# A change to a kernel

A Trainium2 kernel in Tile. Each change is traced through the code before it is run; then its result is given, and at the end why.

## The inputs

From the reference program:

~~~python
D_MODEL = 1024
BATCH = 1
SEQ = 128
DEPTH = 1
DEC_BATCH = 1
DEC_SEQ = 2048
PAST_LEN = 128
GRID_W = 64
W_BR = 512
N_BRANCH = 3
H_A = 4
DK = 128
DV = 128
CONV_K = 3
DELTA_CHUNK = 64
G_B = 4
CH_B = W_BR // G_B
CHUNK_B = 128
G_C = 4
CH_C = W_BR // G_C
N_IN = 3 * W_BR + 4 * H_A + 6 * W_BR + N_BRANCH * D_MODEL
EPS = 1e-6
kernel_name = 'hybrid_delta_sgu_fourier_flow_step'
_drawn_inputs = setup_inputs
def setup_inputs(seed: int = 0) -> dict:
    key = jax.random.key(seed)
    ks = jax.random.split(key, 24)
    nrm = lambda k, s: jax.random.normal(k, s, jnp.float32)
    dt = jnp.exp(jax.random.uniform(ks[8], (DEPTH, 2, H_A), jnp.float32) * (np.log(0.1) - np.log(0.001)) + np.log(0.001))
    return {
        'x_prompt': nrm(ks[0], (BATCH, SEQ, D_MODEL)),
        'x_sample': nrm(ks[1], (DEC_BATCH, DEC_SEQ, D_MODEL)),
        'state_delta': 0.5 * nrm(ks[2], (DEC_BATCH, DEPTH, 2, H_A, DK, DV)),
        'c': nrm(ks[3], (DEC_BATCH, D_MODEL)),
        'c_ctx': nrm(ks[4], (D_MODEL,)),
        'ln_g': 1.0 + 0.05 * nrm(ks[5], (DEPTH, D_MODEL)),
        'w_ada': 0.5 * D_MODEL ** -0.5 * nrm(ks[6], (DEPTH, D_MODEL, 3 * D_MODEL)),
        'b_ada': 0.02 * nrm(ks[7], (DEPTH, 3 * D_MODEL)),
        'w_in': D_MODEL ** -0.5 * nrm(ks[9], (DEPTH, D_MODEL, N_IN)),
        'conv_w': CONV_K ** -0.5 * nrm(ks[10], (DEPTH, CONV_K, 3 * W_BR)),
        'a_log': jnp.log(jax.random.uniform(ks[11], (DEPTH, 2, H_A), jnp.float32, 1.0, 16.0)),
        'dt_bias': dt + jnp.log(-jnp.expm1(-dt)),
        'o_norm_g': 1.0 + 0.05 * nrm(ks[12], (DEPTH, DV)),
        'sgu_norm_g': 1.0 + 0.05 * nrm(ks[13], (DEPTH, W_BR)),
        'w_spatial': CHUNK_B ** -0.5 * nrm(ks[14], (DEPTH, G_B, CHUNK_B, CHUNK_B)),
        'b_spatial': 1.0 + 0.02 * nrm(ks[15], (DEPTH, G_B, CHUNK_B)),
        'w_branch': W_BR ** -0.5 * nrm(ks[16], (DEPTH, N_BRANCH, W_BR, D_MODEL)),
        'w_out': D_MODEL ** -0.5 * nrm(ks[17], (DEPTH, D_MODEL, D_MODEL)),
        'final_g': 1.0 + 0.05 * nrm(ks[18], (D_MODEL,)),
    }
def setup_inputs(seed=0):
    import zlib
    import numpy as np
    out = dict(_drawn_inputs(seed))
    spreads = {}
    factors = {'state_delta': 4.312, 'o_norm_g': 8.0, 'sgu_norm_g': 8.0, 'b_spatial': 8.0}
    for name, (base, spread) in spreads.items():
        noise = np.random.default_rng([zlib.crc32(name.encode()), seed]).standard_normal(out[name].shape)
        drawn = base * np.exp(spread * noise) if base else spread * noise
        out[name] = __import__('jax').numpy.asarray(drawn.astype(out[name].dtype))
    for name, factor in factors.items():
        out[name] = (out[name] * factor).astype(out[name].dtype)
    return out
~~~

## The kernel

This version passes the check below. Parts that the changes do not touch are left out, as marked.

~~~python
import math
from contextlib import ExitStack
import numpy as np
import concourse.bass as bass
import concourse.tile as tile
from concourse import mybir
from concourse._compat import with_exitstack
F32 = mybir.dt.float32
F16 = mybir.dt.float16
I32 = mybir.dt.int32
BF16 = mybir.dt.bfloat16
AF = mybir.ActivationFunctionType
ALU = mybir.AluOpType
PSUM = bass.MemoryType.PSUM
DRAM = bass.MemoryType.DRAM
AX = mybir.AxisListType
P = 128
D = 1024
KT = 8
NS = 2048
NP = 128
NTOK = NS + NP
NCH = NTOK // P
H = 4
WB = 512
EPS = 1e-6
C_QKV, C_BD, C_ZA, C_U, C_V, C_ZB, C_XC, C_ZC, C_G = 0, 1536, 1552, 2064, 2576, 3088, 3600, 4112, 4624
QUOTA = 1.6
SCAN = 1.39
MT = 0.015
XB = 4
AD = (0, 2, 4, 6)
CQ = 545
FS = 4096.0
TBS = [(0, 512), (512, 512), (1024, 512), (1536, 512), (2048, 128)]
_CONSTS = [
# ... lines 37 to 41 left out
_COFF = {}
# ... lines 43 to 46 left out
_CW = _n
_CF = _COFF["dft2"][0]
# ... lines 49 to 84 left out
    def bd(ms):
        m = np.zeros((P, P))
        for n_, x in enumerate(ms):
            m[n_ * 32:(n_ + 1) * 32, n_ * 32:(n_ + 1) * 32] = x
        return m
# ... lines 90 to 98 left out
def hybrid_flow_kernel(ctx: ExitStack, tc: tile.TileContext, x_prompt, x_sample, state_delta, c, c_ctx, ln_g, w_ada,
# ... lines 100 to 102 left out
    V, A, G, PE, SY = nc.vector, nc.scalar, nc.gpsimd, nc.tensor, nc.sync
    uid, rot = [0], [0]
    def nm(s):
        uid[0] += 1
        return f"{s}_{uid[0]}"
    def pool(stack, name, bufs, **kw):
        return stack.enter_context(tc.tile_pool(name=name, bufs=bufs, **kw))
    def sb(pl, shape, tag, dt=F32, bufs=None):
        kw = {} if bufs is None else {"bufs": bufs}
        return pl.tile(list(shape), dt, tag=tag, name=nm(tag), **kw)
    cp = pool(ctx, "cp", 1)
    xnp = pool(ctx, "xnp", 1)
    wp = pool(ctx, "wp", 2)
# ... lines 116 to 121 left out
    def bank(pl, shape, tag="b"):
        if pl is ps_d:
            rot[0] += 1
            pl = ps_d[rot[0] % 3]
        return pl.tile(list(shape), F32, tag=tag, name=nm(tag))
    def dram(name, shape, dt=F32):
        return drp.tile(list(shape), dt, tag=name, name=name)
# ... lines 129 to 132 left out
    K = {n_: cst[:, a:b] for n_, (a, b) in _COFF.items() if b <= _CF}
# ... lines 134 to 138 left out
    def mm(out, l, r, start=True, stop=True):
        PE.matmul(out, l, r, start=start, stop=stop)
    def mm3(out, l, r):
        mm(out, l[0], r[0], True, False)
        mm(out, l[0], r[1], False, False)
        mm(out, l[1], r[0], False, True)
    def rsqrt(out, ss, mul, w):
        V.tensor_scalar(out, ss, mul, EPS, ALU.mult, ALU.add)
        G.tensor_tensor(out, out, mhalf.to_broadcast([P, w]), ALU.pow)
    def widened(ss, pl, tag):
        sb16 = sb(pl, [P, 1], tag + "b", BF16)
        V.tensor_copy(sb16, ss)
        return sb16
    def scales(ss, pl, tag, sb16=None):
        ps = bank(ps_x, [P, 1])
        mm(ps, ones16, widened(ss, pl, tag) if sb16 is None else sb16)
        t = sb(pl, [P, 4], tag)
        V.tensor_copy(t[:, 0:1], ps)
        h = t[:, 3:4].bitcast(I32)
        V.tensor_scalar(h, t[:, 0:1].bitcast(I32), 24, None, ALU.logical_shift_right)
        V.tensor_scalar(t[:, 1:2].bitcast(I32), h, -8388608.0, 204.0 * 8388608, ALU.mult, ALU.add)
        V.tensor_scalar(t[:, 2:3].bitcast(I32), h, 8388608.0, 50.0 * 8388608, ALU.mult, ALU.add)
        return t[:, 1:2], t[:, 2:3]
    def load_w(src, nkt, cols=P, hi=None, lo=None, tag="w", bufs=5):
        return convert(read_w(src, nkt, cols, tag), nkt, cols, hi, lo, tag, bufs)
    def read_w(src, nkt, cols=P, tag="w"):
        st = sb(wp, [P, nkt, cols], "wst" if cols == P else tag + "st", bufs=2 if cols == P else 1)
        SY.dma_start(st, src.rearrange("(k p) c -> p k c", p=P))
        return st
    def converting(w, st, nkt, cols=P, hi=None, lo=None, tag="w", bufs=5):
        wpool = bwp[0] if tag == "b" else wp
        if tag == "z":
# ... lines 171 to 174 left out
        w.hi = sb(wpool, [P, nkt, cols], tag + "hi", F16, bufs=bufs) if hi is None else hi
        w.lo = sb(wpool, [P, nkt, cols], tag + "lo", F16, bufs=bufs) if lo is None else lo
        ss = sb(wp, [P, 1], "wss", bufs=4)
        A.activation(w.lo, st, AF.Square, accum_out=ss)
# ... lines 179 to 187 left out
        w.inv = sb(wp, [P, 1], "winv", bufs=10)
        V.tensor_mul(w.inv, inv, isx)
        yield
        A.activation(w.hi, st, AF.Copy, scale=s)
        V.scalar_tensor_tensor(w.lo, st, s, w.hi, ALU.mult, ALU.subtract)
    def convert(st, nkt, *args, **kw):
        w = _W()
        for _ in converting(w, st, nkt, *args, **kw):
            pass
        return w
    xh = sb(xnp, [P, KT, NTOK], "xh", F16)
    xl = sb(xnp, [P, KT, NTOK], "xl", F16)
    def gemm_T(ps, w, c0, rh, rl, nkt=KT, start=True, stop=True):
        for k in range(nkt):
            mm(ps, w.hi[:, k, c0:c0 + P], rh[:, k, :], start and k == 0, False)
            mm(ps, w.hi[:, k, c0:c0 + P], rl[:, k, :], False, False)
            mm(ps, w.lo[:, k, c0:c0 + P], rh[:, k, :], False, stop and k == nkt - 1)
            if k % 2:
                pace.part(rh.shape[-1] / 400)
    def gemm_N(ps, lh, ll, w, c0, n, nkt=KT):
        for k in range(nkt):
            mm(ps, lh[:, k, :], w.hi[:, k, c0:c0 + n], k == 0, False)
            mm(ps, lh[:, k, :], w.lo[:, k, c0:c0 + n], False, False)
            mm(ps, ll[:, k, :], w.hi[:, k, c0:c0 + n], False, k == nkt - 1)
    w_in_, w_ada_, b_ada_ = w_in[0], w_ada[0], b_ada[0]
    xs_, xp_ = x_sample[0], x_prompt[0]
    def xrows(t0, n):
        return xs_[t0:t0 + n, :] if t0 < NS else xp_[t0 - NS:t0 - NS + n, :]
# ... lines 216 to 222 left out
        for db in range(KT):
# ... lines 224 to 228 left out
    def read_next():
        if len(wread) < min(len(wdone) - len(wsteps) + 2, len(wlist)):
            src, nkt, tag, bufs = wlist[len(wread)]
            wread.append(read_w(src, nkt))
    def begin():
        i = len(wdone)
        if i >= goal[0] or (wlist[i][2] == "b" and not bwp):
            return False
        if len(wread) == i:
            read_next()
        wdone.append(_W())
        wsteps.append(converting(wdone[i], wread[i], wlist[i][1], tag=wlist[i][2], bufs=wlist[i][3]))
        return True
    def weight_step():
        if wlate[0] > 0:
            wlate[0] -= 1
            if wlate[0] == 0:
                read_next()
        if wsteps or begin():
            if next(wsteps[0], 1):
                wsteps.pop(0)
                wlate[0] = 2
    def fetch(upto):
        goal[0] = max(goal[0], min(upto, len(wlist)))
    def getw(n=1, ahead=0):
        i = wnext[0]
        wnext[0] += n
        fetch(i + n)
        while len(wdone) - len(wsteps) < i + n:
            weight_step()
        fetch(i + n + ahead)
        r = wdone[i:i + n]
        return r[0] if n == 1 else r
    def ahead(n):
        fetch(wnext[0] + n)
    class Pace:
        def __init__(self):
            self.gen, self.acc, self.quota, self.fine, self.given = None, 0.0, 1.0, False, 0.0
        def start(self, gen, quota):
            self.gen, self.acc, self.quota = gen, 0.0, quota
        def part(self, us):
            if self.fine:
                self.given += us
                self.steps(us)
        def tick(self, us):
            weight_step()
            self.steps(us - self.given)
            self.given = 0.0
        def steps(self, us):
            self.acc += us
            while self.gen is not None and self.acc >= self.quota:
                self.acc -= self.quota
                if next(self.gen, 0) == 0:
                    self.gen = None
        def drain(self):
            while self.gen is not None:
                if next(self.gen, 0) == 0:
                    self.gen = None
# ... lines 287 to 298 left out
    NPRM = 65
    prm = sb(p0p, [NPRM, P], "prm", bufs=1)
    pc = sb(cp, [P, NPRM], "pc")
    def columns():
        SY.dma_start(prm[0:8, :], ln_g.rearrange("o (k p) -> (o k) p", p=P))
        SY.dma_start(prm[8:44, :], conv_w[0].rearrange("t (k p) -> (t k) p", p=P))
        SY.dma_start(prm[44:48, :], sgu_norm_g.rearrange("o (k p) -> (o k) p", p=P))
        SY.dma_start(prm[48:49, :], o_norm_g)
        SY.dma_start(prm[49:65, :], b_ada[0, 0:2 * D].rearrange("(k p) -> k p", p=P))
        pp = bank(ps_x, [P, NPRM])
        PE.transpose(pp, prm, ident[:NPRM, :NPRM])
        V.tensor_copy(pc, pp)
# ... lines 311 to 317 left out
    def ada_sum(acc, st, ks, fresh=True):
        for g in range(2):
            for i, k in enumerate(ks):
                if i == 0 and fresh:
                    V.tensor_scalar(acc[:, g, :], st[:, i, :], scT[:, k, g:g + 1], None, ALU.mult)
                else:
                    V.scalar_tensor_tensor(acc[:, g, :], st[:, i, :], scT[:, k, g:g + 1], acc[:, g, :], ALU.mult, ALU.add)
    pa = bank(ps_x, [P, 16, 2])
    xts = {}
    def load_x(t0, tn):
        xt = sb(p0p, [P, tn // P, D], "xt")
        SY.dma_start(xt, xrows(t0, tn).rearrange("(j p) d -> p j d", p=P))
        xts[t0] = xt
# ... lines 331 to 408 left out
    def h3(ap):
        return ap.rearrange("p (h x) -> p h x", h=H)
    LP = NTOK + 4
# ... lines 412 to 424 left out
    CN = _CW - _CF
    cf = sb(pool(cfs, "cfp", 1), [P, 2, CN], "cf", F16)
    def fourier_consts():
        for c0 in range(0, CN, WB):
            c1 = min(c0 + WB, CN)
            st = sb(ep, [P, c1 - c0], "st", bufs=3)
            SY.dma_start(st, consts[:, _CF + c0:_CF + c1])
            yield
            A.copy(cf[:, 0, c0:c1], st)
            V.tensor_tensor(cf[:, 1, c0:c1], st, cf[:, 0, c0:c1], ALU.subtract)
            yield
    v4s = ExitStack()
    v4p = pool(v4s, "v4p", 1)
    v4.extend(sb(v4p, [P, 4, KT, P], n_, F16) for n_ in ("v4hi", "v4lo"))
    a1 = ExitStack()
    a1p = pool(a1, "a1p", 2)
    def decays():
# ... lines 442 to 459 left out
        NH = 2 * NCH * H
# ... lines 461 to 466 left out
        al = sb(a1p, [P, 2, H], "al", bufs=1)
# ... lines 468 to 474 left out
        A.activation(e0, e0, AF.Exp, scale=-1.0)
# ... lines 476 to 490 left out
        HN = NH // 2
# ... lines 492 to 511 left out
        def rows_of(t):
            if t % 5 in (0, 1):
                row = sb(dq, [P, 2, WB], "dc", bufs=2)
            elif t % 5 == 2:
                row = sb(dx, [P, 1024], "E").rearrange("p (d x) -> p d x", d=2)
            else:
                if t % 5 == 3:
                    xb[0] = sb(dx, [P, 2048], "XB")
                row = xb[0][:, (t % 5 - 3) * 1024:(t % 5 - 2) * 1024].rearrange("p (d x) -> p d x", d=2)
            row = row.rearrange("p d (h i) -> p d h i", h=H)
            for d in range(2):
                SY.dma_start(row[:, d], gamR[d, t * H:(t + 1) * H, :].rearrange("h (o i) -> o h i", o=1).to_broadcast([P, H, P]))
            return row
        def flush(t, row):
            A.activation(row, row, AF.Exp)
            A.dma_start(decD[t], row.rearrange("p d h i -> p d (h i)"))
        xb = [None]
        ready = [rows_of(t) for t in range(3)]
        yield 1
        last = None
# ... lines 532 to 573 left out
    wsn = sb(ep, [P, WB], "st", bufs=3).rearrange("p (g q) -> p g q", g=4)
# ... lines 575 to 585 left out
    GROUPS = [[16], list(range(0, 4)), list(range(4, 8)), list(range(8, 12)), list(range(12, 16))]
# ... lines 587 to 589 left out
    def chunk_off(t):
        return t * P if t < 16 else NS + 2
    def bc(col, n):
        return col.rearrange("p (h o) -> p h o", o=1).to_broadcast([P, H, n])
    d2 = pool(dl, "dqc", 1, side="right")
    def rows(part, t):
        x = sb(d2, [P, H, P], "kq" if part else "qr", bufs=3 if part else 2)
        SY.dma_start(x, qkvD[part * 4:part * 4 + 4, :, chunk_off(t):chunk_off(t) + P].rearrange("h p t -> p h t"))
        return x
    owed = []
    def late(dst, src):
        if owed:
            SY.dma_start(*owed.pop())
        if dst is not None:
            owed.append((dst, src))
    def prep(g, ci, t, nxt, held):
# ... lines 606 to 608 left out
        def turned(part):
            ps = bank(ps_d, [P, WB])
            for h in range(H):
                PE.transpose(ps[:, hs(h)], cur[part][:, h, :], ident)
            return ps
        def norm(ps, i):
            sq = sb(dq, [P, WB], "sq")
            for h in range(H):
                A.activation(sq[:, hs(h)], ps[:, hs(h)], AF.Square, accum_out=ss[:, i, h:h + 1])
            V.tensor_scalar(ss[:, i, :], ss[:, i, :], EPS, None, ALU.add)
            G.tensor_tensor(ss[:, i, :], ss[:, i, :], mhalf.to_broadcast([P, H]), ALU.pow)
        def more(key, make):
            if nxt is not None:
                held[key] = make()
# ... lines 623 to 638 left out
        T = sb(d2, [P, 2, WB], "T", F16)
# ... lines 640 to 678 left out
    def decay_rows(t):
        dc = sb(dq, [P, 2, WB], "dc", bufs=2)
        SY.dma_start(dc, decD[t])
        return dc
    def base_inverse(g):
        nt = len(GROUPS[g])
        nb = 16 * nt
        XB = sb(dx, [P, 2048], "XB")
        X, tmp = XB[:, 0:1024], XB[:, 1024:2048]
        E = sb(dx, [P, 1024], "E")
# ... lines 689 to 694 left out
        for _ in range(8):
# ... lines 696 to 717 left out
    def zeroed(cols, tag):
        t = sb(dq, [P, cols], tag, F16)
        G.memset(t, 0.0)
        return t
    def level(d, t):
# ... lines 723 to 742 left out
        ES = Ef.rearrange("p (h b l w c) -> p h b l w c", h=H, b=4, l=2, w=2)
        wT, wR = 1 - d, d
        rows = lambda a, b: slice(64 * a + 32 * b, 64 * a + 32 * b + 32)
        first, second = slice(64 * a0, 64 * a0 + 64), slice(64 - 64 * a0, 128 - 64 * a0)
# ... lines 747 to 778 left out
        yield R16
        def negated(hi, lo, src):
            A.activation(hi, src, AF.Copy, scale=-1.0 / FS)
            V.scalar_tensor_tensor(lo, src, -1.0 / FS, hi, ALU.mult, ALU.subtract)
# ... lines 783 to 789 left out
        Q = q_hi[0]
# ... lines 791 to 794 left out
        A.activation(Qv[second, 0], ps[second], AF.Copy, scale=1.0 / FS)
# ... lines 796 to 804 left out
    def split(t_, src, scale=1.0):
        A.activation(t_[:, 0, :], src, AF.Copy, scale=scale)
        V.scalar_tensor_tensor(t_[:, 1, :], src, scale, t_[:, 0, :], ALU.mult, ALU.subtract)
# ... lines 808 to 829 left out
    def scan():
# ... lines 831 to 844 left out
        loaded = step_loads(0)
        lev = level(0, 16)
        R = next(lev)
        for _ in range(14):
# ... lines 849 to 857 left out
        for i_, (d, s_, t) in enumerate(order):
            if s_ == 0:
                S = S16 = None
# ... lines 861 to 932 left out
        for _ in att:
# ... lines 934 to 950 left out
        A.activation(of, o, AF.Square, accum_out=oss[0][:, t:t + 1])
# ... lines 952 to 977 left out
        for i_, (g, ci, t) in enumerate(seq):
# ... lines 979 to 999 left out
        for _ in scan():
# ... lines 1001 to 1005 left out
    def silu_unit(ti, w, by=None):
        t0, tn = TBS[ti]
        ps = bank(ps_mm, [P, tn])
        gemm_T(ps, w, 0, xh[:, :, t0:t0 + tn], xl[:, :, t0:t0 + tn])
        sg = sb(ep, [P, tn], "sg", bufs=4)
        with tc.high_priority():
            A.activation(sg, ps, AF.Sigmoid, scale=w.inv)
        with tc.high_priority():
            V.scalar_tensor_tensor(sg, ps, w.inv if by is None else by, sg, ALU.mult, ALU.mult)
        return sg
    def gate_unit(n, g, ti, w, src, sg=None, own=False):
        t0, tn = TBS[ti]
        if sg is None:
            own = True
            sg = silu_unit(ti, w)
        o = sb(ep, [P, tn], "st", bufs=3)
        G.tensor_tensor(o, sg, src, ALU.mult)
        A.activation(sg, o, AF.Square, accum_out=oss[n][:, g * 5 + ti:g * 5 + ti + 1])
        G.dma_start(obD[n][g, :, t0:t0 + tn], o)
        pace.tick(tn / 100 if own else 0.2)
# ... lines 1026 to 1039 left out
    def spatial(t, vn):
        vs = sb(bp, [P, 4, P], "vs", bufs=4)
        ps = bank(ps_x, [P, 4, P])
        for g in range(4):
            mm(ps[:, g, :], vn[:, g, :], wsT[:, g, :])
        for g in range(4):
            V.scalar_tensor_tensor(vs[:, g, :], ps[:, g, :], sgug(g), bsp[:, g, :], ALU.mult, ALU.add)
        vout.append((t, vs))
    def vstore():
        t, vs = vout.pop(0)
        SY.dma_start(vsD[:, :, t * P:(t + 1) * P].rearrange("g p t -> p g t"), vs)
# ... lines 1051 to 1053 left out
        ts = slice(t * P, (t + 1) * P)
# ... lines 1055 to 1061 left out
        sq = sb(ep, [P, WB], "st", bufs=3)
# ... lines 1063 to 1110 left out
    XS, YS, PS_ = 2.0 ** -15, 2.0 ** -3, 2.0 ** -4
    for g in range(4):
        xw, zw = getw(2, 2)
        for gh in range(1):
# ... lines 1115 to 1119 left out
            def columns_of(q, xc):
                if q < 16:
                    ps = bank(ps_x, [P, 4, 64, 2])
                    for i in range(4):
                        mm3(ps[:, i].rearrange("p a b -> p (a b)"), [xc[:, l, i, :] for l in range(2)], K["dft2"])
                    hi, lo = [Y1[:, l, :, 2 * q:2 * q + 8].rearrange("p k (t r) -> p t k r", r=2) for l in range(2)]
                    A.copy(hi, ps)
                    V.tensor_tensor(lo, ps, hi, ALU.subtract)
                    return None
                ps = bank(ps_x, [P, 2 * P])
                mm3(ps, [xc[:, l, 0, :] for l in range(2)], K["dftcs"])
                yp = sb(fp, [P, 2, 4, P], "xc", F16, bufs=2)[:, :, 0:2].rearrange("p l a b -> p l (a b)")
                A.activation(yp[:, 0], ps, AF.Copy, scale=PS_)
                V.scalar_tensor_tensor(yp[:, 1], ps, PS_, yp[:, 0], ALU.mult, ALU.subtract)
                return yp
            prev = None
            for q in range(0, NCH, 4):
                qn = min(4, NCH - q)
                ps = bank(ps_mm, [P, qn, P])
                for i in range(qn):
# ... lines 1140 to 1142 left out
                xc = sb(fp, [P, 2, qn, P], "xc", F16, bufs=2)
                with tc.high_priority():
                    A.activation(xc[:, 0], ps, AF.Copy, scale=XS)
                    V.scalar_tensor_tensor(xc[:, 1], ps, XS, xc[:, 0], ALU.mult, ALU.subtract)
                if prev is not None:
                    columns_of(*prev)
                prev = (q, xc)
                pace.tick(1.5 * qn)
            yv = yT[:, 0:NS].rearrange("p (r k) -> p k r", k=64)
            def rows_in(q4):
                ps = bank(ps_x, [P, 4, P])
                for qq in range(4):
                    pl = q4 * 4 + qq
                    mm3(ps[:, qq, :], [Y1[:, l, pl * 4:pl * 4 + 4, :].rearrange("p a r -> p (a r)") for l in range(2)], K["dfth"])
                X2 = X2s[q4 % 2]
                for part, d_, s_ in ((0, slice(0, 65), slice(0, 65)), (1, slice(1, 64), slice(65, P))):
                    A.copy(X2[:, 0, :, part, d_], ps[:, :, s_])
                    V.tensor_tensor(X2[:, 1, :, part, d_], ps[:, :, s_], X2[:, 0, :, part, d_], ALU.subtract)
                V.tensor_copy(X2[:, :, :, 0, 127:64:-1], X2[:, :, :, 0, 1:64])
                V.tensor_scalar(X2[:, :, :, 1, 127:64:-1], X2[:, :, :, 1, 1:64], -1.0, None, ALU.mult)
                return X2
            def rows_out(q4, X2):
                pu = bank(ps_mm, [P, 4, P])
                for qq in range(4):
                    ca, cb = ("rc", "rms") if qq < 2 else (("rxa", "rxb") if (q4, qq) == (0, 2) else ("rms", "rmc"))
                    for i_, c_ in enumerate((ca, cb)):
                        x_, k_ = [X2[:, l, qq, i_, :] for l in range(2)], K[c_]
                        mm(pu[:, qq, :], x_[0], k_[0], i_ == 0, False)
                        mm(pu[:, qq, :], x_[0], k_[1], False, False)
                        mm(pu[:, qq, :], x_[1], k_[0], False, i_ == 1)
                us = sb(fp, [P, 8, 32], "us", bufs=2)
                A.copy(us.rearrange("p k r -> p (k r)"), pu[:, 2:4].rearrange("p a r -> p (a r)"))
                uc = pu[:, 0:2].rearrange("p a (k r) -> p (a k) r", r=32)
                k0, k1 = max(1, 8 * q4), 8 * q4 + 8
                n0 = k0 - 8 * q4
                V.tensor_tensor(yv[:, k0:k1, :], uc[:, n0:8, :], us[:, n0:8, :], ALU.add)
                V.tensor_tensor(yv[:, 64 - k0:64 - k1:-1, :], uc[:, n0:8, :], us[:, n0:8, :], ALU.subtract)
                if n0:
                    A.copy(yv[:, 0, :], uc[:, 0, :])
                    A.copy(yv[:, 32, :], us[:, 0, :])
            yp = columns_of(*prev)
            fronts, held = [], None
            for q4 in range(5):
                if q4 < 3:
                    fronts.append(silu_unit(q4, zw, zc))
                    pace.tick(4.0)
                nx = rows_in(q4) if q4 < 4 else None
                if held is not None:
                    rows_out(q4 - 1, held)
                    pace.tick(2.5)
                held = nx
                if q4 == 2:
                    ps = bank(ps_x, [P, P])
                    for i_, kc in enumerate(([k_[:, 0:P] for k_ in K["dftcs"]], K["dftms"])):
                        y_ = [yp[:, l, i_ * P:(i_ + 1) * P] for l in range(2)]
                        mm(ps, kc[0], y_[0], i_ == 0, False)
                        mm(ps, kc[0], y_[1], False, False)
                        mm(ps, kc[1], y_[0], False, i_ == 1)
                    A.activation(yT[:, NS:NTOK], ps, AF.Copy, scale=YS / PS_)
            for ti, (t0, tn) in enumerate(TBS):
                gate_unit(2, g, ti, zw, yT[:, t0:t0 + tn], fronts[ti] if ti < 3 else silu_unit(ti, zw, zc), ti > 2)
    fs.close()
# ... lines 1205 to 1207 left out
    HALVES = [(0, 1024, TBS[0:2]), (1024, 1152, TBS[2:])]
    ms_ = ExitStack()
    bwp.append(pool(ms_, "bwp", 1))
    big = pool(ms_, "big", 1)
    o16 = sb(big, [P, 2, 4, NTOK], "big", F16)
    def branch_scale(n, cols):
        ss = sb(ep, [P, 1], "bss2")
        V.tensor_reduce(ss, oss[n][:, 0:cols], AX.X, ALU.add)
        return scales(ss, ep, "bsc")
    def branch_block(n, s, t0, tn):
        for g in range(4):
            st = sb(ep, [P, tn], "st", bufs=3)
            SY.dma_start(st, obD[n][g, :, t0:t0 + tn])
            yield
            A.activation(o16[:, 0, g, t0:t0 + tn], st, AF.Copy, scale=s)
            V.scalar_tensor_tensor(o16[:, 1, g, t0:t0 + tn], st, s, o16[:, 0, g, t0:t0 + tn], ALU.mult, ALU.subtract)
    def merge(n, first, inv, each=None, halves=HALVES, mid=None, then=None):
        steps, sinv = iter(()), None
        for db in range(KT):
            gw, bw = getw(2, 2)
            binv = sb(ep, [P, 2], "binv")
            V.tensor_mul(binv[:, 0:1], inv, bw.inv)
            V.tensor_mul(binv[:, 1:2], binv[:, 0:1], sx)
            if each is not None:
                each(db)
            if db == KT - 1 and then is not None:
                s_, sinv = branch_scale(*then)
            for h0, hn, tbs in halves:
                mrow = sb(big, [P, hn], "mrow", bufs=2)
                if not first:
                    SY.dma_start(mrow, mD[db][:, h0:h0 + hn])
                if each is not None and (n == 0 or db > 3):
                    next(gates, 0)
                for t0, tn in tbs:
                    if first and db == 0:
                        for tb in TBS[0:2] if t0 == 0 else TBS[TBS.index((t0, tn)) + 1:][:1]:
                            for _ in branch_block(n, s1_, *tb):
                                pass
                    ps = bank(ps_mm, [P, tn])
                    gemm_T(ps, gw, 0, xh[:, :, t0:t0 + tn], xl[:, :, t0:t0 + tn])
                    sg = sb(ep, [P, tn], "sg", bufs=4)
                    with tc.high_priority():
                        A.activation(sg, ps, AF.Sigmoid, scale=gw.inv)
                    ps = bank(ps_mm, [P, tn])
                    gemm_T(ps, bw, 0, o16[:, 0, :, t0:t0 + tn], o16[:, 1, :, t0:t0 + tn], nkt=4)
                    mr = mrow[:, t0 - h0:t0 - h0 + tn]
                    if first:
                        with tc.high_priority():
                            V.scalar_tensor_tensor(mr, ps, binv[:, 1:2], sg, ALU.mult, ALU.mult)
                    else:
                        with tc.high_priority():
                            V.scalar_tensor_tensor(sg, ps, binv[:, 1:2], sg, ALU.mult, ALU.mult)
                        G.tensor_tensor(mr, mr, sg, ALU.add)
                    pace.tick(tn * MT)
                    if sinv is not None:
                        for _ in steps:
                            pass
                        steps = branch_block(then[0], s_, t0, tn)
                        next(steps, 0)
                (SY if first else G).dma_start(mD[db][:, h0:h0 + hn], mrow)
                if mid is not None and db == KT - 1:
                    mid(h0)
        for _ in steps:
            pass
        return sinv
    gateD = dram("gate", [2, D])
    def gate_rows():
        for blk in range(4):
            cs = slice(2 * D + blk * 256, 2 * D + (blk + 1) * 256)
            acc = sb(ep, [P, 512], "sg", bufs=4).rearrange("p (g c) -> p g c", g=2)
            for k0 in range(0, KT, 4):
                st = sb(wp, [P, 4, 256], "wst", bufs=2)
                SY.dma_start(st, w_ada_[k0 * P:(k0 + 4) * P, cs].rearrange("(k p) c -> p k c", p=P))
                yield 1
                ada_sum(acc, st, range(k0, k0 + 4), k0 == 0)
                yield 1
            gr = sb(ep, [P, 512], "st", bufs=3)[0:2, 0:256]
# ... lines 1285 to 1290 left out
    gates = gate_rows()
    s1_, inv_ = branch_scale(1, 20)
    inv_ = merge(1, True, inv_, then=(2, 20))
    def finish_delta(db):
        if db == KT - 1:
            pace.drain()
    inv_ = merge(2, False, inv_, finish_delta, then=(0, 17))
    cs_.close()
    orp = pool(ctx, "orp", 1, side="right")
    whi = sb(orp, [P, KT, D], "wohi", F16)
    wlo = sb(orp, [P, KT, D], "wolo", F16)
    wos = sb(orp, [P, KT + 1], "wos")
    twD = dram("tw", [P, 4, 4, 1024], F16)
    wsc = []
    def out_squares(i):
        st = read_w(w_out[0][:, i * P:(i + 1) * P], KT)
        A.activation(sb(orp, [P, KT, P], "t16", F16, bufs=2), st, AF.Square, accum_out=wos[:, i:i + 1])
    def out_pair(j):
        if not wsc:
            V.tensor_reduce(wos[:, KT:KT + 1], wos[:, 0:KT], AX.X, ALU.add)
            wsc.extend(scales(wos[:, KT:KT + 1], orp, "osc"))
        s = wsc[0]
        left, right = [read_w(w_out[0][:, i * P:(i + 1) * P], KT) for i in (j, j + 4)]
        for i, st in ((j, left), (j + 4, right)):
            hi, lo = [w_[:, :, i * P:(i + 1) * P] for w_ in (whi, wlo)]
            A.activation(hi, st, AF.Copy, scale=s)
            V.scalar_tensor_tensor(lo, st, s, hi, ALU.mult, ALU.subtract)
        b11, b21, b12, b22 = left[:, 0:4], left[:, 4:8], right[:, 0:4], right[:, 4:8]
        tf = sb(orp, [P, 4, P], "tf")
        for n, (x_, y_, op_) in enumerate(((b12, b11, ALU.subtract), (b22, b12, ALU.subtract), (tf, b11, ALU.add),
                                           (b21, tf, ALU.subtract))):
            G.tensor_tensor(tf, x_, y_, op_)
            t16 = sb(orp, [P, 2, 4, P], "t16", F16, bufs=2)
            A.activation(t16[:, 0], tf, AF.Copy, scale=s)
            V.scalar_tensor_tensor(t16[:, 1], tf, s, t16[:, 0], ALU.mult, ALU.subtract)
            SY.dma_start(twD[:, n, j], t16.rearrange("p l k c -> p (l k c)"))
    def m_load(t, pl, tag):
        mt = sb(pl, [P, KT, P], tag, bufs=3 if tag == "mt" else 2)
        SY.dma_start(mt, mD[:, :, t * P:(t + 1) * P].rearrange("k p t -> p k t"))
        return mt
    def m_scale(mts):
        jk = sb(orp, [P, KT, P], "t16", F16, bufs=2)
        ss = sb(orp, [P, 3], "mss", bufs=2)
        for i, mt in enumerate(mts):
            A.activation(jk, mt, AF.Square, accum_out=ss[:, i:i + 1])
        if len(mts) > 1:
            V.tensor_add(ss[:, 2:3], ss[:, 0:1], ss[:, 1:2])
        s, inv = scales(ss[:, 2:3] if len(mts) > 1 else ss[:, 0:1], orp, "msc")
        minv = sb(orp, [P, 1], "minv", bufs=3)
        V.tensor_mul(minv, inv, wsc[1])
        return s, minv
    def halved(hi, lo, src, s):
        A.activation(hi, src, AF.Copy, scale=s)
        V.scalar_tensor_tensor(lo, src, s, hi, ALU.mult, ALU.subtract)
    def out_single(t):
        mt = m_load(t, big, "mrow")
        mh, ml = [sb(orp, [P, KT, P], n_, F16) for n_ in ("mh", "ml")]
        with tc.high_priority():
            s, minv = m_scale([mt])
            halved(mh, ml, mt, s)
        return mh, ml, minv
    def pair_sums(ts, pl, tag):
        a, b = [m_load(t, pl, tag) for t in ts]
        s, minv = m_scale([a, b])
        sf = sb(orp, [P, 4, 4, P], "sf")
        a11, a12, a21, a22 = a[:, 0:4], a[:, 4:8], b[:, 0:4], b[:, 4:8]
        G.tensor_tensor(sf[:, 0], a21, a22, ALU.add)
        G.tensor_tensor(sf[:, 1], sf[:, 0], a11, ALU.subtract)
        G.tensor_tensor(sf[:, 2], a11, a21, ALU.subtract)
        G.tensor_tensor(sf[:, 3], a12, sf[:, 1], ALU.subtract)
        return a, b, sf, s, minv
    def pair_operands(i, a, b, sf, s, minv):
        v = xl.rearrange("p k t -> p (k t)")[:, (i % 2) * 7168:(i % 2 + 1) * 7168].rearrange("p (l s k c) -> p l s k c", l=2, s=7, k=4)
        with tc.high_priority():
            halved(v[:, 0, 0:2].rearrange("p s k c -> p (s k) c"), v[:, 1, 0:2].rearrange("p s k c -> p (s k) c"), a, s)
            halved(v[:, 0, 2], v[:, 1, 2], b[:, 4:8], s)
            halved(v[:, 0, 3:7], v[:, 1, 3:7], sf, s)
        return v, minv
    gp, pre = [], []
    def half_gate(i):
        t = sb(ep, [P, 512], "st", bufs=3)
        SY.dma_start(t, gateD[1:2, i * 512:(i + 1) * 512].to_broadcast([P, 512]))
        gp.append(t)
    PAIRS = [(t, t + 1) for t in list(range(8, 16, 2)) + list(range(0, 8, 2))]
    def ahead_out(h0):
        if h0:
            pre.append(out_single(16))
            pre.append(pair_sums(PAIRS[0], wp, "wst"))
            for i in range(2):
                half_gate(i)
    def tail(db):
        if db < 3:
            for i in range(3 * db, min(3 * db + 3, KT)):
                out_squares(i)
        elif db < 7:
            out_pair(db - 3)
        if db == KT - 1:
            for _ in gates:
                pass
    merge(0, False, inv_, tail, HALVES[::-1], ahead_out)
    ms_.close()
    tw = xh.rearrange("p k t -> p (k t)")[:, 0:16384].rearrange("p (n j l k c) -> p n j l k c", n=4, j=4, l=2, k=4)
    for n in (2, 0, 1, 3):
        SY.dma_start(tw[:, n].rearrange("p j l k c -> p j (l k c)"), twD[:, n])
    nxt = pair_operands(0, *pre[1])
    op = pool(ctx, "op", 2)
    def rows_of(t):
        hh = sb(op, [P, D], "hh", bufs=5)
        SY.dma_start(hh, xrows(t * P, P))
        return hh
    h16 = rows_of(16)
    gb = sb(op, [P, D], "gb", bufs=1)
    SY.dma_start(gb, gateD[0:1, :].to_broadcast([P, D]))
    fg = sb(op, [P, D], "fg", bufs=1)
    SY.dma_start(fg, final_g[None, :].to_broadcast([P, D]))
    jk = sb(op, [P, D], "ojk", F16, bufs=1)
    def final(hh, t, sq=None):
        ss2 = sb(op, [P, 1], "hss")
        if sq is None:
            A.activation(jk, hh, AF.Square, accum_out=ss2)
        else:
            V.tensor_add(ss2, sq[:, 0:1], sq[:, 1:2])
        rsqrt(ss2, ss2, 1.0 / D, 1)
        for cs in ([slice(0, D)] if sq is None else [slice(0, 512), slice(512, D)]):
            V.scalar_tensor_tensor(hh[:, cs], hh[:, cs], ss2, fg[:, cs], ALU.mult, ALU.mult)
            SY.dma_start(y_sample[0, t * P:(t + 1) * P, cs] if t < 16 else y_prompt[0, :, cs], hh[:, cs])
    mh, ml, minv = pre[0]
    wo = _W()
    wo.hi, wo.lo = whi, wlo
    for i in range(2):
        cs = slice(i * 512, (i + 1) * 512)
        ps = bank(ps_mm, [P, 512])
        gemm_N(ps, mh, ml, wo, i * 512, 512)
        with tc.high_priority():
            V.scalar_tensor_tensor(gp[i], ps, minv, gp[i], ALU.mult, ALU.mult)
        G.tensor_tensor(h16[:, cs], gp[i], h16[:, cs], ALU.add)
    final(h16, 16)
    def raw(kk, cc):
        return lambda l, k: (whi, wlo)[l][:, 4 * kk + k, 512 * cc:512 * cc + 512]
    def mixed(n):
        return lambda l, k: tw[:, n, :, l, k, :]
    L, R = slice(0, 512), slice(512, D)
    for i_, (ta, tb) in enumerate(PAIRS):
        end = i_ == len(PAIRS) - 1
        v, minv = nxt
        ha, hb = rows_of(ta), rows_of(tb)
        part = sb(op, [P, 2], "part")
        def gated(dst, src, cs):
            with tc.high_priority():
                V.scalar_tensor_tensor(dst, src, minv, gb[:, cs], ALU.mult, ALU.mult)
        def added(hh, src, cs, last=False):
            (V if last else G).tensor_tensor(hh[:, cs], src, hh[:, cs], ALU.add)
        def temp():
            return sb(ep, [P, 512], "sg", bufs=4)
        def formed(slot, w, even):
            ps = bank(ps_mm if even else ps_d, [P, 512])
            for k in range(4):
                mm(ps, v[:, 0, slot, k, :], w(0, k), k == 0, False)
                mm(ps, v[:, 0, slot, k, :], w(1, k), False, False)
                mm(ps, v[:, 1, slot, k, :], w(0, k), False, k == 3)
            return ps
        def kept(ps):
            t = temp()
            with tc.high_priority():
                A.copy(t, ps)
            return t
        def joined(dst, ps, other):
            with tc.high_priority():
                V.tensor_tensor(dst, ps, other, ALU.add)
            return dst
        u1 = kept(formed(0, raw(0, 0), True))
        u2 = joined(temp(), formed(4, mixed(2), False), u1)
        c11 = joined(u1, formed(1, raw(1, 0), True), u1)
        gated(c11, c11, L)
        added(ha, c11, L)
        u5 = kept(formed(3, mixed(0), False))
        u3 = joined(temp(), formed(5, mixed(1), True), u2)
        G.tensor_tensor(u2, u2, u5, ALU.add)
# ... lines 1469 to 1473 left out
        added(ha, c12, R)
        final(ha, ta)
        c21 = joined(u3, formed(2, mixed(3), True), u3)
        gated(c21, c21, L)
        added(hb, c21, L, end)
        if end:
            A.activation(jk[:, R], hb[:, R], AF.Square, accum_out=part[:, 1:2])
            A.activation(jk[:, L], hb[:, L], AF.Square, accum_out=part[:, 0:1])
        final(hb, tb, part if end else None)
        if not end:
            nxt = pair_operands(i_ + 1, *pair_sums(PAIRS[i_ + 1], op, "mt"))
_INS = ['x_prompt', 'x_sample', 'state_delta', 'c', 'c_ctx', 'ln_g', 'w_ada', 'b_ada', 'w_in', 'conv_w', 'a_log',
        'dt_bias', 'o_norm_g', 'sgu_norm_g', 'w_spatial', 'b_spatial', 'w_branch', 'w_out', 'final_g']
_OUTS = [((1, NP, D), 'float32'), ((1, NS, D), 'float32'), ((1, 1, 2, H, P, P), 'float32')]
def kernel(**inputs):
    import numpy as _np
    import concourse.bacc as _bacc
    import concourse.tile as _tile
    from concourse import mybir as _mybir
    from concourse.bass_utils import run_bass_kernel_spmd as _run
    nc = _bacc.Bacc("TRN2", target_bir_lowering=False, num_devices=1)
    arrays, args = {}, []
    for name in _INS + ["consts"]:
        a = _const_array() if name == "consts" else _np.ascontiguousarray(inputs[name])
        arrays[f"in_{name}_dram"] = a
        args.append(nc.dram_tensor(f"in_{name}_dram", a.shape, _mybir.dt.from_np(a.dtype), kind="ExternalInput").ap())
    for i, (shape, dtype) in enumerate(_OUTS):
        dt = _mybir.dt.from_np(_np.dtype(dtype))
        args.append(nc.dram_tensor(f"out_{i}_dram", shape, dt, kind="ExternalOutput").ap())
    with _tile.TileContext(nc, schedule_with_timeline_sim=True) as tc:
        hybrid_flow_kernel(tc, *args)
    r = _run(nc, [arrays], core_ids=[0])
    return tuple(r.results[0][f"out_{i}_dram"] for i in range(len(_OUTS)))
~~~

## The check

Each version is built for the chip and then run in the instruction-level simulator with its race detector on. The run must end, and the outputs must be finite and agree with the reference within bounds. A version can fail by a data race, a semaphore race, a deadlock, NaN or inf, wrong values, a read of memory that it has not written, or a refusal by the build. The simulator fills memory that was never written with NaN and refuses most reads of bytes that still belong to an earlier tile. Tile gives a tile its slot at its first write; tiles of one tag take their slots in the order in which the code first writes them, while other ready work may be reordered; a deadlock over slots is found when the kernel is built. The race detector takes semaphore waits and drains, with what follows from them, as order. Queue order serves between TensorE's matmuls and transposes, except in the row-tile case below; on another engine it does not order a compute instruction's write after an earlier compute instruction's read, whatever the distance. It also counts as data races, when nothing orders them, two engines on one PSUM bank and 32-partition quadrant, reads included; two matmuls from different row tiles of one tiling mode into one bank and quadrant; and two Pool instructions in which different Q7 cores both read or both write the same 16 partitions, the cores being counted from each operand's start partition. A wait on an engine's compute instruction covers its earlier compute instructions. Most reads of SBUF or PSUM bytes last written under another tensor's name are refused, padding included.

## Change 1, to the kernel above

~~~diff
--- before.py
+++ after.py
@@ -1221,7 +1221,7 @@
             yield
             A.activation(o16[:, 0, g, t0:t0 + tn], st, AF.Copy, scale=s)
             V.scalar_tensor_tensor(o16[:, 1, g, t0:t0 + tn], st, s, o16[:, 0, g, t0:t0 + tn], ALU.mult, ALU.subtract)
-    def merge(n, first, inv, each=None, halves=HALVES, mid=None, then=None):
+    def merge(n, first, inv, each=None, halves=HALVES, mid=None, then=None, work=iter(())):
         steps, sinv = iter(()), None
         for db in range(KT):
             gw, bw = getw(2, 2)
@@ -1259,6 +1259,7 @@
                             V.scalar_tensor_tensor(sg, ps, binv[:, 1:2], sg, ALU.mult, ALU.mult)
                         G.tensor_tensor(mr, mr, sg, ALU.add)
                     pace.tick(tn * MT)
+                    next(work, 0)
                     if sinv is not None:
                         for _ in steps:
                             pass
@@ -1302,30 +1303,63 @@
     wos = sb(orp, [P, KT + 1], "wos")
     twD = dram("tw", [P, 4, 4, 1024], F16)
     wsc = []
-    def out_squares(i):
-        st = read_w(w_out[0][:, i * P:(i + 1) * P], KT)
-        A.activation(sb(orp, [P, KT, P], "t16", F16, bufs=2), st, AF.Square, accum_out=wos[:, i:i + 1])
-    def out_pair(j):
-        if not wsc:
-            V.tensor_reduce(wos[:, KT:KT + 1], wos[:, 0:KT], AX.X, ALU.add)
-            wsc.extend(scales(wos[:, KT:KT + 1], orp, "osc"))
+    def block(i):
+        return read_w(w_out[0][:, i * P:(i + 1) * P], KT)
+    def out_weights():
+        kept = tc.keep_in_program_order
+        st = None
+        for i in range(KT + 1):
+            last, st = st, block(i) if i < KT else None
+            if last is not None:
+                kept(A.activation(sb(orp, [P, KT, P], "t16", F16, bufs=2), last, AF.Square, accum_out=wos[:, i - 1:i]))
+            yield
+            yield
+        kept(V.tensor_reduce(wos[:, KT:KT + 1], wos[:, 0:KT], AX.X, ALU.add))
+        wsc.extend(scales(wos[:, KT:KT + 1], orp, "osc"))
         s = wsc[0]
-        left, right = [read_w(w_out[0][:, i * P:(i + 1) * P], KT) for i in (j, j + 4)]
-        for i, st in ((j, left), (j + 4, right)):
-            hi, lo = [w_[:, :, i * P:(i + 1) * P] for w_ in (whi, wlo)]
-            A.activation(hi, st, AF.Copy, scale=s)
-            V.scalar_tensor_tensor(lo, st, s, hi, ALU.mult, ALU.subtract)
-        b11, b21, b12, b22 = left[:, 0:4], left[:, 4:8], right[:, 0:4], right[:, 4:8]
-        tf = sb(orp, [P, 4, P], "tf")
-        for n, (x_, y_, op_) in enumerate(((b12, b11, ALU.subtract), (b22, b12, ALU.subtract), (tf, b11, ALU.add),
-                                           (b21, tf, ALU.subtract))):
-            G.tensor_tensor(tf, x_, y_, op_)
-            t16 = sb(orp, [P, 2, 4, P], "t16", F16, bufs=2)
-            A.activation(t16[:, 0], tf, AF.Copy, scale=s)
-            V.scalar_tensor_tensor(t16[:, 1], tf, s, t16[:, 0], ALU.mult, ALU.subtract)
-            SY.dma_start(twD[:, n, j], t16.rearrange("p l k c -> p (l k c)"))
+        order_, ready = [0, 4, 1, 5, 2, 6, 3, 7, None, None], []
+        b_, st = None, None
+        for i in range(10):
+            prev, last, b_, st = b_, st, order_[i], block(order_[i]) if order_[i] is not None else None
+            if last is not None:
+                hi, lo = [w_[:, :, prev * P:(prev + 1) * P] for w_ in (whi, wlo)]
+                kept(A.activation(hi, last, AF.Copy, scale=s))
+                kept(V.scalar_tensor_tensor(lo, last, s, hi, ALU.mult, ALU.subtract))
+                if prev > 3:
+                    ready.extend((n, prev - 4) for n in range(4))
+            yield
+            for _ in range(2):
+                if ready:
+                    quarter_sum(*ready.pop(0))
+                yield
+        while ready:
+            quarter_sum(*ready.pop(0))
+            yield
+    tf_ = []
+    def quarter_sum(n, j):
+        kept = tc.keep_in_program_order
+        quarter = lambda kk, cc: [w_[:, 4 * kk:4 * kk + 4, (4 * cc + j) * P:(4 * cc + j + 1) * P] for w_ in (whi, wlo)]
+        b11, b12, b21, b22 = [quarter(kk, cc) for kk in range(2) for cc in range(2)]
+        if not tf_:
+            tf_.append(sb(orp, [P, 4, P], "tf"))
+        tf = tf_[0]
+        if n < 2:
+            (ah, al), (bh, bl) = (b12, b11) if n == 0 else (b22, b12)
+            kept(V.tensor_tensor(tf, ah, bh, ALU.subtract))
+            kept(V.tensor_tensor(tf, tf, al, ALU.add))
+            kept(V.tensor_tensor(tf, tf, bl, ALU.subtract))
+        elif n == 2:
+            for x_ in b11:
+                kept(V.tensor_tensor(tf, tf, x_, ALU.add))
+        else:
+            kept(V.tensor_tensor(tf, b21[0], tf, ALU.subtract))
+            kept(V.tensor_tensor(tf, tf, b21[1], ALU.add))
+        t16 = sb(orp, [P, 2, 4, P], "t16", F16, bufs=2)
+        kept(A.copy(t16[:, 0], tf))
+        kept(V.tensor_tensor(t16[:, 1], tf, t16[:, 0], ALU.subtract))
+        SY.dma_start(twD[:, n, j], t16.rearrange("p l k c -> p (l k c)"))
     def m_load(t, pl, tag):
-        mt = sb(pl, [P, KT, P], tag, bufs=3 if tag == "mt" else 2)
+        mt = sb(pl, [P, KT, P], tag, bufs=4 if tag == "mt" else 2)
         SY.dma_start(mt, mD[:, :, t * P:(t + 1) * P].rearrange("k p t -> p k t"))
         return mt
     def m_scale(mts):
@@ -1349,23 +1383,30 @@
             s, minv = m_scale([mt])
             halved(mh, ml, mt, s)
         return mh, ml, minv
-    def pair_sums(ts, pl, tag):
-        a, b = [m_load(t, pl, tag) for t in ts]
+    def pair_sums(a, b):
         s, minv = m_scale([a, b])
+        yield
         sf = sb(orp, [P, 4, 4, P], "sf")
         a11, a12, a21, a22 = a[:, 0:4], a[:, 4:8], b[:, 0:4], b[:, 4:8]
         G.tensor_tensor(sf[:, 0], a21, a22, ALU.add)
         G.tensor_tensor(sf[:, 1], sf[:, 0], a11, ALU.subtract)
         G.tensor_tensor(sf[:, 2], a11, a21, ALU.subtract)
         G.tensor_tensor(sf[:, 3], a12, sf[:, 1], ALU.subtract)
-        return a, b, sf, s, minv
+        summed.append((a, b, sf, s, minv))
     def pair_operands(i, a, b, sf, s, minv):
         v = xl.rearrange("p k t -> p (k t)")[:, (i % 2) * 7168:(i % 2 + 1) * 7168].rearrange("p (l s k c) -> p l s k c", l=2, s=7, k=4)
-        with tc.high_priority():
-            halved(v[:, 0, 0:2].rearrange("p s k c -> p (s k) c"), v[:, 1, 0:2].rearrange("p s k c -> p (s k) c"), a, s)
-            halved(v[:, 0, 2], v[:, 1, 2], b[:, 4:8], s)
-            halved(v[:, 0, 3:7], v[:, 1, 3:7], sf, s)
-        return v, minv
+        operands.append((v, minv))
+        halved(v[:, 0, 0:2].rearrange("p s k c -> p (s k) c"), v[:, 1, 0:2].rearrange("p s k c -> p (s k) c"), a, s)
+        yield
+        halved(v[:, 0, 2], v[:, 1, 2], b[:, 4:8], s)
+        yield
+        for h in (slice(0, 2), slice(2, 4)):
+            halved(v[:, 0, 3:7][:, h], v[:, 1, 3:7][:, h], sf[:, h], s)
+            yield
+    def run(gen):
+        for _ in gen:
+            pass
+    summed, operands = [], []
     gp, pre = [], []
     def half_gate(i):
         t = sb(ep, [P, 512], "st", bufs=3)
@@ -1375,24 +1416,20 @@
     def ahead_out(h0):
         if h0:
             pre.append(out_single(16))
-            pre.append(pair_sums(PAIRS[0], wp, "wst"))
+            run(pair_sums(*[m_load(t, wp, "wst") for t in PAIRS[0]]))
             for i in range(2):
                 half_gate(i)
     def tail(db):
-        if db < 3:
-            for i in range(3 * db, min(3 * db + 3, KT)):
-                out_squares(i)
-        elif db < 7:
-            out_pair(db - 3)
         if db == KT - 1:
             for _ in gates:
                 pass
-    merge(0, False, inv_, tail, HALVES[::-1], ahead_out)
+    merge(0, False, inv_, tail, HALVES[::-1], ahead_out, work=out_weights())
     ms_.close()
     tw = xh.rearrange("p k t -> p (k t)")[:, 0:16384].rearrange("p (n j l k c) -> p n j l k c", n=4, j=4, l=2, k=4)
     for n in (2, 0, 1, 3):
         SY.dma_start(tw[:, n].rearrange("p j l k c -> p j (l k c)"), twD[:, n])
-    nxt = pair_operands(0, *pre[1])
+    with tc.high_priority():
+        run(pair_operands(0, *summed[0]))
     op = pool(ctx, "op", 2)
     def rows_of(t):
         hh = sb(op, [P, D], "hh", bufs=5)
@@ -1414,6 +1451,7 @@
         for cs in ([slice(0, D)] if sq is None else [slice(0, 512), slice(512, D)]):
             V.scalar_tensor_tensor(hh[:, cs], hh[:, cs], ss2, fg[:, cs], ALU.mult, ALU.mult)
             SY.dma_start(y_sample[0, t * P:(t + 1) * P, cs] if t < 16 else y_prompt[0, :, cs], hh[:, cs])
+    loaded = [m_load(t, op, "mt") for t in PAIRS[1]]
     mh, ml, minv = pre[0]
     wo = _W()
     wo.hi, wo.lo = whi, wlo
@@ -1425,6 +1463,7 @@
             V.scalar_tensor_tensor(gp[i], ps, minv, gp[i], ALU.mult, ALU.mult)
         G.tensor_tensor(h16[:, cs], gp[i], h16[:, cs], ALU.add)
     final(h16, 16)
+    run(pair_sums(*loaded))
     def raw(kk, cc):
         return lambda l, k: (whi, wlo)[l][:, 4 * kk + k, 512 * cc:512 * cc + 512]
     def mixed(n):
@@ -1432,7 +1471,15 @@
     L, R = slice(0, 512), slice(512, D)
     for i_, (ta, tb) in enumerate(PAIRS):
         end = i_ == len(PAIRS) - 1
-        v, minv = nxt
+        v, minv = operands[i_]
+        def coming():
+            if i_ + 2 < len(PAIRS):
+                nx = [m_load(t, op, "mt") for t in PAIRS[i_ + 2]]
+            if not end:
+                yield from pair_operands(i_ + 1, *summed[i_ + 1])
+            if i_ + 2 < len(PAIRS):
+                yield from pair_sums(*nx)
+        ahead_ = coming()
         ha, hb = rows_of(ta), rows_of(tb)
         part = sb(op, [P, 2], "part")
         def gated(dst, src, cs):
@@ -1448,6 +1495,7 @@
                 mm(ps, v[:, 0, slot, k, :], w(0, k), k == 0, False)
                 mm(ps, v[:, 0, slot, k, :], w(1, k), False, False)
                 mm(ps, v[:, 1, slot, k, :], w(0, k), False, k == 3)
+            next(ahead_, 0)
             return ps
         def kept(ps):
             t = temp()
@@ -1480,8 +1528,7 @@
             A.activation(jk[:, R], hb[:, R], AF.Square, accum_out=part[:, 1:2])
             A.activation(jk[:, L], hb[:, L], AF.Square, accum_out=part[:, 0:1])
         final(hb, tb, part if end else None)
-        if not end:
-            nxt = pair_operands(i_ + 1, *pair_sums(PAIRS[i_ + 1], op, "mt"))
+        run(ahead_)
 _INS = ['x_prompt', 'x_sample', 'state_delta', 'c', 'c_ctx', 'ln_g', 'w_ada', 'b_ada', 'w_in', 'conv_w', 'a_log',
         'dt_bias', 'o_norm_g', 'sgu_norm_g', 'w_spatial', 'b_spatial', 'w_branch', 'w_out', 'final_g']
 _OUTS = [((1, NP, D), 'float32'), ((1, NS, D), 'float32'), ((1, 1, 2, H, P, P), 'float32')]
~~~

### Trace

1. Hunks in diff order.
 - `merge` gains `work=iter(())`.
 - `merge` calls `next(work, 0)` once per token block, after `pace.tick`.
 - `out_squares`/`out_pair` become the generator `out_weights` with `quarter_sum`. These touch tags "wst" (2 slots), "t16" (2) and "tf" (1), plus `wos`, `whi`, `wlo` and `twD`. "mt" gets 4 slots.
 - `pair_sums` and `pair_operands` become generators that append to `summed` and `operands`. They touch "sf", "msc", "mss", "minv" and halves of `xl`.
 - `tail` loses the out-weight calls; `merge(0, ...)` receives `work=out_weights()`.
 - `loaded` and one `pair_sums` are moved before the pair loop. `coming()` is advanced once per `formed` and run out at the end of each pair.

2. Arithmetic of `quarter_sum`. `quarter(kk, cc)` takes rows `4*kk:4*kk+4` and columns `(4*cc+j)*P`, so `b11, b12, b21, b22` are (0,0), (0,1), (1,0), (1,1). The removed code had b21 = `left[:, 4:8]` and b12 = `right[:, 0:4]`, which is the same assignment.
 For n=0, tf = b12-b11. For n=1, tf = b22-b12. For n=2, b11 hi and lo are added. For n=3, tf = b21 minus that. These match the old four sums, and the scale `s` is already inside `whi`/`wlo`, so `A.copy` without a scale is right. The values formed are equal up to rounding.
 VectorE reads SBUF F16 and writes F32 or F16 in SBUF, which are ordinary operands.

3. Does the in-place `tf` survive the yields between n=1, n=2 and n=3? `ready.pop(0)` keeps n in order for one j, and the next j is appended only when the next pair is complete. At i=2 prev=4 appends j=0; n=0,1 run at i=2 and n=2,3 at i=3. At i=4 prev=5 appends j=1, done at i=4 and i=5. No other j lands between, so the running sum is intact.

4. How far is `out_weights` driven? Supply first. `merge(0, ..., HALVES[::-1], ...)` runs `for db in range(KT)` with KT=8. The halves hold `TBS[2:]` (3 blocks) and `TBS[0:2]` (2 blocks), so 5 per db. `next(work, 0)` is called 8*5 = 40 times.
 Demand: the first loop runs `range(KT + 1)`, 9 trips with two unconditional `yield`s, so 18 yields. The second loop runs `range(10)` with one `yield` and then two more inside `for _ in range(2)`, where the `yield` stands outside `if ready`. That is 3 per trip, 30 yields. The total is 48 before the trailing `while ready`.

5. Trips by hand. Call 1 loads block 0. Call 3 loads block 1 and squares block 0. Call 17 squares block 7, and call 18 reaches the eighteenth yield. Call 19 runs the reduction, `scales` and i=0 (loads block 0). Second-loop yield y is reached at call 18+y.
 - i=1 begins at call 22: hi/lo of block 0.
 - i=2 at call 25: block 4, with j=0 n=0,1 at calls 26 and 27.
 - i=6 at call 37: block 6, with j=2 n=0 at call 38 and n=1 at call 39.
 - i=7 at call 40: `block(7)` is read and hi/lo of block 3 are written; the generator stops at that yield.
 Calls 41 onwards would have formed j=2 n=2,3, then block 7 at i=8 and all of j=3.

6. Is the generator finished elsewhere? The object exists only as the argument `work=out_weights()`. Within `merge`, all printed, the only use is `next(work, 0)`. The final loop there is `for _ in steps: pass`, and `steps` is another iterator. `tail` at db=7 drains `gates`, not `work`. `run` is applied to `pair_sums`, `pair_operands` and `ahead_`, never to `work`. After `merge` returns nothing holds the generator, so eight calls' worth and the trailing loop are never traced.

7. Consequences. Never written are `whi`/`wlo[:, :, 896:1024]`, `twD[:, 2, 2]`, `twD[:, 3, 2]` and `twD[:, 0:4, 3]`.
 Readers: `SY.dma_start(tw[:, n]..., twD[:, n])` for n = 2, 0, 1, 3 reads all four j. The first one, n=2, already covers j=2 and j=3, which have no writer. Then `gemm_N(ps, mh, ml, wo, i * 512, 512)` at i=1 reads `whi` columns 512 to 1023, of which the last 128 have no writer. `raw(kk, 1)` would read the same columns.
 No other line writes these tiles: `whi` and `wlo` are new in "orp" and are written only in `out_weights`, and `twD` only in `quarter_sum`. The bytes of `whi` are therefore either never written or last written under an earlier tile's name.

8. Slots of "wst" around `ahead_out`. `mid(1024)` runs after call 38, when block 3 is loaded but its hi/lo code comes at call 40. The two `m_load(t, wp, "wst")` tiles follow it in slot order, and the second needs block 3's slot. Could this close a cycle? The readers of block 3 need block 3, `s` and what `keep_in_program_order` puts in front of them; if that does not need the pair's tiles, reordered ready work can free the slot. If `keep_in_program_order` tied the ScalarE copy to the unkept Squares in `m_scale`, they would stand in front and the build would find a cycle. Its body is not printed, so this remains only a possibility.

9. Pair pipeline. `operands[0]` comes from `summed[0]`, and `summed[1]` from `run(pair_sums(*loaded))`. In pair 0, `coming()` makes operands 1 and sums for pair 2; in pair 1, operands 2 and sums for pair 3; in pair 2, operands 3 and sums for pair 4, and so on up to pair 6, which makes only operands 7. Each index exists before `v, minv = operands[i_]` because `run(ahead_)` ends every pair.
 "sf" has one slot: each `pair_sums` follows the `pair_operands` that reads the old sums. "mt" needs two pairs at once, 4 slots. "minv" has 3 slots and pair 3's takes pair 0's after its use. `xl` halves alternate at 7168 elements, 14336 of 17408. This part holds.

10. Weighing. The step 6 fault is certain on every schedule: the loads of `twD` and the second half of `gemm_N` read regions with no writer. A refused read of unwritten or foreign bytes comes first; NaN from the fill is the alternative form of the same fault. A build deadlock in step 8 is possible but rests on unseen behaviour. The forecast is a failure by reading memory that was never written.

Verdict before the run: it reads memory that it has not written, or goes out of bounds (chance of passing: 3 in 100).

### Result

The version produced NaN or inf.

~~~text
NonfiniteError: tw_23216 has 131072 nan elements, 25%
~~~

## Trying a fix

Steps 4 to 7 found this. The 25% of `tw_23216`, 131072 of 524288 elements, is one of four j missing, which fits `twD[:, 0]` or `twD[:, 1]`; n=2 would lack half. `out_weights` must fit forty calls; the doubled `yield` in its square loop overspends by nine.

~~~diff
--- before.py
+++ after.py
@@ -1314,5 +1314,4 @@
                 kept(A.activation(sb(orp, [P, KT, P], "t16", F16, bufs=2), last, AF.Square, accum_out=wos[:, i - 1:i]))
             yield
-            yield
         kept(V.tensor_reduce(wos[:, KT:KT + 1], wos[:, 0:KT], AX.X, ALU.add))
         wsc.extend(scales(wos[:, KT:KT + 1], orp, "osc"))
~~~

The loops now yield 9 + 30 = 39 times, and `ready` is empty after i=9, so 40 calls trace every write of `whi`, `wlo` and `twD`. Block 7 is read out at call 34, before `ahead_out` follows call 38, so no weight block then holds a "wst" slot. The new interleaving of "wst" and "t16" could still deadlock, and the pair loop has not yet been shown to run; both seem less likely than a pass. Chance of passing: 85 in 100.

The patched version passed the check.

The pass confirms that everything `twD` and `whi`/`wlo` owe is written before it is read and that no slot deadlock arises; the patched version was not run on a chip. In the first try, "overspends by nine" is the saving: the overrun is 48 - 40 = eight. The patch cures the fault, giving up one call's gap between successive block loads of the square loop. Running the generator out after `merge` is another place, not run.

## Why change 1 failed

The rule comes from the code: `out_weights()` emits only what `next(work, 0)` reaches, so every write that is read later must be reached within the calls, or something must run the generator out. Before the change, `tail` called `out_squares` and `out_pair` directly, and each ran to its end whatever the number of token blocks.

The fault would reach a chip too: stale DRAM and stale `whi`/`wlo` columns would enter the output products (not run).

The trace in hindsight. The forecast was right that the version fails and about the cause, but its verdict named a read of unwritten memory where the check reported NaN or inf. Steps 4 to 7 decided it, and they recount correctly. Step 10 is false in "A refused read of unwritten or foreign bytes comes first": the run reported NaN values, not a refusal. Step 7 names n=2 as the first load, but the message fits n=0 or n=1; why that one came up first is not shown. Step 8's possible deadlock rested on the unprinted `keep_in_program_order`. The build completed, so that doubt is settled for this version; in the patched version the last weight block is read out of its "wst" slot by call 34, before `ahead_out` loads its pair after call 38.

To carry over. When work moves into a generator advanced once per loop trip, count the yields in front of its last needed instruction against the calls: either the calls reach that instruction, or something must run the generator out before its results are read.
